# Two mixer and mixture-of-experts layers, then a gated two-attention block

A Trainium2 kernel in Tile, and a series of changes to it. Each change is traced through the code, then its result is given.

For each of two layers the kernel runs a token mixer and then a mixture of 32 experts handled in 11 rounds, and a final block with two attentions and gates follows. The large weight matrices pass through one `queue`: `pump` gives the next load a tag from the list `free`, writes a [128, 2048] tile of that tag from the sync queue, and `done` puts the tag back once the code has used the chunk (a borrowed tag only while `lent` is set). Besides the five `w` slots, the expert chunks borrow slots of `a`, `b`, `y`, `hi`, `lo` and `x` that `lend` adds to `free`. While `x` is lent, the residual lives in `xh` and `xl`. Tile orders the engines by the reads and writes of each tile and by slot release, so the tags chosen while the code is traced decide which load waits for which reader.

## The inputs

The reference program's inputs, by name, type and shape:

~~~text
x: float32 [1, 256, 1024]
positions: int32 [1, 256]
attn_norm: float32 [2, 1024]
w_in: float32 [2, 1024, 2472]
m_conv_w: float32 [2, 4, 768]
m_conv_b: float32 [2, 768]
m_gate_bias: float32 [2, 8]
a_q_norm: float32 [2, 256]
a_kv_norm: float32 [2, 128]
a_w_uq: float32 [2, 256, 576]
a_w_ukv: float32 [2, 128, 768]
a_q_head_norm: float32 [2, 96]
a_k_head_norm: float32 [2, 96]
c_v_norm: float32 [2, 256]
c_w_s: float32 [2, 4, 128, 128]
c_b_s: float32 [2, 4, 128]
mix_out_norm: float32 [2, 1024]
w_out: float32 [2, 1024, 1024]
ffn_norm: float32 [2, 1024]
w_group: float32 [2, 1024, 4]
b_group: float32 [2, 4]
w_expert: float32 [2, 1024, 32]
b_expert: float32 [2, 32]
w1: float32 [2, 32, 1024, 256]
w3: float32 [2, 32, 1024, 256]
w2: float32 [2, 32, 256, 1024]
norm_w_2: float32 [1, 1024]
w_in_2: float32 [1, 1024, 6144]
merge_gate_b_2: float32 [1, 2048]
q_norm_w_2: float32 [1, 64]
k_norm_w_2: float32 [1, 64]
rel_bias_2: float32 [8, 32]
w_up_moba_2: float32 [1, 512, 1024]
w_up_sb_2: float32 [1, 512, 1024]
w_out_2: float32 [1, 1024, 1024]
~~~

## The kernel

This version passes the check below. Parts that the changes do not touch are left out, as marked.

~~~python
import math
from contextlib import ExitStack
import numpy as np
import concourse.bass as bass
import concourse.tile as tile
from concourse import mybir
from concourse._compat import with_exitstack
F32 = mybir.dt.float32
F32R = mybir.dt.float32r
BF = mybir.dt.bfloat16
I32 = mybir.dt.int32
AF = mybir.ActivationFunctionType
OP = mybir.AluOpType
AX = mybir.AxisListType.X
PSUM = bass.MemoryType.PSUM
SP = mybir.EngineType.SP
L = 2
D = 1024
NEG = -1e30
EPS = 1e-6
NE = 32
STATIC = 8
WIDE = 12
SLOTS = 64
ROUNDS = [(64, [a, a + 1]) if a < WIDE else (32, list(range(a, a + 4))) for a in (0, 2, 12, 16, 4, 6, 20, 24, 8, 10, 28)]
NR = len(ROUNDS)
LOADS = (0, 1, 4, 2, 3, 5, 6, 7, 8, 9, 10)
LATE = [e for r in ROUNDS[-2:] for e in r[1]]
N8 = dict(w=5, hi=2, lo=2, h=2, a=6, b=3, y=1, x=1)
N2 = dict(a=2, b=3, c=5)
NPS = dict(acc=4, a=2, b=2)
EARLY = (6, 8, 10)
W_IN_CHUNKS = (256, 256, 256, 256, 200, 192, 192, 96, 256, 256, 256)
W_IN_OFF = [0]
for _c in W_IN_CHUNKS:
    W_IN_OFF.append(W_IN_OFF[-1] + _c)
VC = dict(attn=0, ffn=8, mix=16, conv_w=24, conv_b=56, gate=64, aq=66, akv=68, qh=69, kh=70, bs=71)
NVC = 75
RC = dict(qr=0, kr=32, cv=64, bias=320)
NRC = 356
ORDER2 = (0, 1, 2, 3, 4, 5, 8, 9, 10, 11, 12, 13, 6, 7, 14, 15, 16, 17, 18, 19, 20, 21, 22, 23)
CC = {}
# ... lines 43 to 47 left out
NCC = _o
NKEEP = CC["neg_gt"][0]
# ... lines 50 to 53 left out
    def put(n, a):
        lo, hi = CC[n]
        c[:a.shape[0], lo:hi] = a
# ... lines 57 to 85 left out
def block_kernel(ctx: ExitStack, tc: tile.TileContext, A, out):
    nc = tc.nc
    cp = ctx.enter_context(tc.tile_pool(name="consts", bufs=1))
    bp = ctx.enter_context(tc.tile_pool(name="big", bufs=1))
    sp = ctx.enter_context(tc.tile_pool(name="small", bufs=2))
    pp = ctx.enter_context(tc.tile_pool(name="psum", bufs=4, space=PSUM))
    dp = ctx.enter_context(tc.tile_pool(name="dram", bufs=1, space=bass.MemoryType.DRAM))
    def shaped(v, shape):
        if len(shape) == 3:
            return v.rearrange("p (a b) -> p a b", a=shape[1])
        if len(shape) == 4:
            return v.rearrange("p (a b c) -> p a b c", a=shape[1], b=shape[2])
        return v
    def big(tag, shape, dt=F32, name="b8"):
        n = int(np.prod(shape[1:]))
        assert n <= 2048
        t = bp.tile([128, 2048], dt, name=name, tag=f"b8_{tag}", bufs=N8[tag])
        return shaped(t[:, :n], shape)
    def bigs(tag, *shapes):
        t = bp.tile([128, 2048], F32, name="b8", tag=f"b8_{tag}", bufs=N8[tag])
        o, r = 0, []
        for sh in shapes:
            n = int(np.prod(sh[1:]))
            r.append(shaped(t[:, o:o + n], sh))
            o += n
        assert o <= 2048
        return r
    def mid(tag, shape, dt=F32, name="m2"):
        n = int(np.prod(shape[1:]))
        assert n <= 512
        t = bp.tile([128, 512], dt, name=name, tag=f"m2_{tag}", bufs=N2[tag])
        return shaped(t[:, :n], shape)
    shared = dict(cum="row", slotT="rb", o1="kr", o2="krs", rest="ka_", t8="kb_", slot="krr", wg="cos_qr", lg="sin_qr", lb="cos_kr", ab="sin_kr",
                  key0="ang", key1="kk", sk="qsc", idm="sqk2", perm="ka_", permb="gc", slotp="krs")
    def small(shape, dt=F32, name="t", bufs=1):
        return sp.tile(shape, dt, name=name, tag=shared.get(name, name), bufs=bufs)
    def mm(tag):
        return pp.tile([128, 512], F32, name="mm", tag=f"ps_{tag}", bufs=NPS[tag])
    def acc():
        return mm("acc")
    queue, loaded, nxt, lent = [], {}, [0], [False]
    order, expert = [], {}
    free = ["w"] * N8["w"]
    def late(key, tag):
        return tag in ("x", "hi", "lo") and key[2] in LATE
    def pump():
        while nxt[0] < len(queue):
            key, ap = queue[nxt[0]]
            if callable(ap) and not order:
                break
            fit = [t for t in free if t == "w" or key[0] == "e" and not late(key, t)]
            if not fit:
                break
            tag = max(fit, key=lambda t: t != "w")
            free.remove(tag)
            t = bp.tile([128, 2048], F32, name="w", tag=f"b8_{tag}", bufs=N8[tag])
            if callable(ap):
                ap = ap()
            for part in (slice(0, 1024), slice(1024, 2048)) if nxt[0] == 0 else (slice(0, ap.shape[1]),):
                nc.sync.dma_start(t[:, part], ap[:, part])
            loaded[key] = t[:, :ap.shape[1]], tag
            nxt[0] += 1
    def reclaim():
        free[:] = [t for t in free if t == "w"]
        lent[0] = False
    def lend(tag, n):
        lent[0] = True
        free.extend([tag] * n)
        pump()
    def take(key):
        return loaded[key][0]
    def done(*keys):
        for k in keys:
            t = loaded.pop(k)[1]
            if t == "w" or lent[0]:
                free.append(t)
        pump()
    def following(l):
        if l < L:
            return ("in", l, 0), A["w_in"][l][:, :8 * W_IN_OFF[1]]
        return ("in2", ORDER2[0]), A["w_in_2"][ORDER2[0]]
    def chunk_of(l, e, c):
        def ap():
            if e not in expert:
                expert[e] = nc.values_load(order[0][0:1, e - STATIC:e - STATIC + 1], engines=[SP], min_val=1,
                                           max_val=NE - STATIC)
            return A["w_e"][l, bass.ds(expert[e] + (STATIC - 1), 1), c].rearrange("e p n -> p (e n)")
        return (("e", l, e, c), A["w_e"][l, e, c] if e < STATIC else ap)
    for l in range(L):
        ex = []
        rounds = [ROUNDS[i][1] for i in LOADS]
        for now, before in zip(rounds + [[]], [[]] + rounds):
            for c in range(2):
                ex.extend(chunk_of(l, e, c) for e in now)
            ex.extend(chunk_of(l, e, 2) for e in before)
        for i in range(len(W_IN_CHUNKS)):
            a, b = W_IN_OFF[i], W_IN_OFF[i + 1]
            if l == 0 or i:
                queue.append((("in", l, i), A["w_in"][l][:, 8 * a:8 * b]))
            if i == 1:
                queue.append((("u", l), A["w_u"][l]))
            if i in EARLY:
                queue.append(ex.pop(0))
        queue.extend((("out", l, i), A["w_out"][l][:, i * 2048:(i + 1) * 2048]) for i in range(4))
        ex.insert(len(ex) - 8, following(l + 1))
        queue.extend(ex)
    for i in ORDER2[1:]:
        queue.append((("in2", i), A["w_in_2"][i]))
    for n in ("w_up_a", "w_up_b"):
        for i in range(2):
            queue.append(((n, i), A[n][i]))
    for i in range(4):
        queue.append((("out2", i), A["w_out_2"][i]))
    split_keys = [k for k, _ in queue if k[0] not in "eu"]
    def split(w):
        n = w.shape[1]
        hi = big("hi", [128, n], F32R, name="whi")
        lo = big("lo", [128, n], F32R, name="wlo")
        for s_ in (slice(0, n // 2), slice(n // 2, n)):
            nc.scalar.activation(hi[:, s_], w[:, s_], AF.Copy)
            nc.vector.tensor_sub(lo[:, s_], w[:, s_], hi[:, s_].bitcast(F32))
        return hi, lo
    def bc(ap, axis, n):
        sh = list(ap.shape)
        sh.insert(axis, n)
        return ap.unsqueeze(axis).to_broadcast(sh)
    eng_i = [0]
    def copy(o, i):
        eng_i[0] ^= 1
        if eng_i[0]:
            nc.scalar.activation(o, i, AF.Copy)
        else:
            nc.vector.tensor_copy(o, i)
    def copy_scaled(o, i, s):
        eng_i[0] ^= 1
        if eng_i[0]:
            nc.scalar.activation(o, i, AF.Identity, bias=0.0, scale=s)
        else:
            nc.vector.tensor_scalar(o, i, s, None, op0=OP.mult)
    def load_row(l):
        t = small([128, NRC], name="row", bufs=1)
        (nc.scalar if l else nc.sync).dma_start(t, A["row"][l:l + 1, :].to_broadcast([128, NRC]))
        row.append(t)
    C = cp.tile([128, NKEEP], F32, name="C")
# ... lines 230 to 233 left out
    vec = [cp.tile([128, NVC], F32, name=f"vec{l}") for l in range(L)]
    nc.scalar.dma_start(vec[0], A["vec"][0])
    C0 = big("b", [128, NCC - NKEEP], name="C0")
    pos_i = cp.tile([128, 2], I32, name="pos_i")
    pump()
    v2 = cp.tile([128, NV2], F32, name="v2")
# ... lines 240 to 246 left out
    def cc(n):
        a, b = CC[n]
        return C[:, a:b] if b <= NKEEP else C0[:, a - NKEEP:b - NKEEP]
    ident = cc("ident")
    bfc = {n: cp.tile([128, 128], BF, name=f"bf_{n}") for n in ("ident", "neg_gt", "neg_lt", "neg_ge", "lt")}
    ones = cp.tile([128, 1], F32, name="ones")
    nc.vector.memset(ones, 1.0)
    nident = cp.tile([128, 4], F32, name="nident")
    nc.vector.tensor_scalar(nident[96:100], ident[96:100, 96:100], -1.0, None, op0=OP.mult)
    ones_bf = cp.tile([128, 1], BF, name="ones_bf")
# ... lines 257 to 269 left out
    def rsq(v, scale=1.0, eps=EPS):
        nc.vector.tensor_scalar(v, v, scale, eps, op0=OP.mult, op1=OP.add)
        rsqrt(v)
    dwide = dp.tile([128, 8, 384], F32, name="dwide")
    def bias_lines():
        relx = cp.tile([33, 8], F32, name="relx")
        nc.vector.tensor_copy(relx[:32], v2[:32, V2["rel"]:V2["rel"] + 8])
        nc.vector.memset(relx[32:33], 1.0)
        ps = mm("b")
        nc.tensor.matmul(ps[:8, :384], relx, cc("bucket")[:33], start=True, stop=True)
        line = mid("b", [128, 384], name="line")[:8]
        nc.vector.tensor_copy(line, ps[:8, :384])
        dline = dp.tile([8, 384], F32, name="dline")
        nc.scalar.dma_start(dline, line)
        nc.scalar.dma_start(dwide, bass.AP(tensor=dline.tensor, offset=dline.offset, ap=[[0, 128], [384, 8], [1, 384]]))
    sinT = cp.tile([128, 2, 16], F32, name="sinT")
    cosT = cp.tile([128, 2, 16], F32, name="cosT")
    def rope_tables():
        posf = cp.tile([128, 2], F32, name="posf")
        nc.vector.tensor_copy(posf, pos_i)
        ang = small([128, 2, 16], name="ang", bufs=1)
        for j in range(2):
            nc.vector.tensor_scalar(ang[:, j], cc("freq"), posf[:, j:j + 1], None, op0=OP.mult)
        kk = small([128, 2, 16], name="kk", bufs=1)
        BIG = 1.5 * 2.0 ** 23
        nc.vector.tensor_scalar(kk, ang, 1.0 / (2 * math.pi), BIG, op0=OP.mult, op1=OP.add)
        nc.vector.tensor_scalar(kk, kk, BIG, None, op0=OP.subtract)
        c1 = 6.28125
        c2 = float(np.float32(np.floor((2 * math.pi - c1) * 2 ** 17) / 2 ** 17))
        c3 = 2 * math.pi - c1 - c2
        for cst in (c1, c2, c3):
            nc.vector.scalar_tensor_tensor(ang, kk, -cst, ang, op0=OP.mult, op1=OP.add)
        nc.vector.tensor_scalar(ang, ang, 3.141592, -3.141592, op0=OP.min, op1=OP.max)
        nc.scalar.activation(sinT, ang, AF.Sin)
        nc.scalar.activation(ang, ang, AF.Abs)
        nc.vector.tensor_scalar(ang, ang, -1.0, math.pi / 2, op0=OP.mult, op1=OP.add)
        nc.scalar.activation(cosT, ang, AF.Sin)
    def warm(n):
        ps = mm("b")
        for _ in range(n):
            nc.tensor.matmul(ps, ones_bf.to_broadcast([128, 128]), ones_bf.to_broadcast([128, 512]), start=True, stop=True)
    def add_x(po, scale=None):
        for n in range(2):
            for j in range(2):
                xa = x[:, j, n * 512:(n + 1) * 512]
                if scale is None:
                    nc.vector.tensor_add(xa, xa, po[j][n])
                else:
                    nc.vector.scalar_tensor_tensor(xa, po[j][n], scale, xa, op0=OP.mult, op1=OP.add)
    def square(s4, j, n):
        junk = mid("a", [128, 512], name="junk")
        nc.scalar.activation(junk, x[:, j, n * 512:(n + 1) * 512], AF.Square, scale=1.0 / 32,
                             accum_out=s4[:, j, n:n + 1])
    def norm(s4):
        r = small([128, 2], name="rx", bufs=2)
        nc.vector.scalar_tensor_tensor(r, s4[:, :, 0], EPS, s4[:, :, 1], op0=OP.add, op1=OP.add)
        rsqrt(r)
        return r
    def norm_stats():
        s4 = small([128, 2, 2], name="ss4")
        for n in range(2):
            for j in range(2):
                square(s4, j, n)
        return norm(s4)
    def across(r):
        ps = mm("b")
        for j in range(2):
            nc.tensor.matmul(ps[:, j * 128:(j + 1) * 128], r[:, j:j + 1].to_broadcast([128, 128]), ident, start=True,
                             stop=True)
        rb = small([128, 256], name="rb", bufs=1)
        nc.vector.tensor_copy(rb, ps[:, :256])
        return rb
    def transpose_x(gain):
        hT, lT = big("h", [128, 8, 256], F32R, name="hT"), big("h", [128, 8, 256], F32R, name="lT")
        for k2 in range(4):
            ps = mm("ab"[k2 % 2]).rearrange("p (a b) -> p a b", a=2)
            for a in range(2):
                k = 2 * k2 + a
                for j in range(2):
                    nc.tensor.transpose(ps[:, a, j * 128:(j + 1) * 128], x[:, j, k * 128:(k + 1) * 128], ident)
                hilo(hT[:, k], lT[:, k], ps[:, a], gain[:, k:k + 1])
        return hT, lT
    def hilo(h, l, src, scale):
        nc.scalar.activation(h, src, AF.Identity, bias=0.0, scale=scale)
        nc.vector.scalar_tensor_tensor(l, src, scale, h.bitcast(F32), op0=OP.mult, op1=OP.subtract)
    def mm3(ps, st, mv, first, last):
        nc.tensor.matmul(ps, st[0], mv[0], start=first, stop=False)
        nc.tensor.matmul(ps, st[0], mv[1], start=False, stop=False)
        nc.tensor.matmul(ps, st[1], mv[0], start=False, stop=last)
    def chan(ps, hT, w, c0, n, na=2, K=8):
        for k in range(K):
            for a in range(na):
                mm3(ps[:n, a], [t[:, k, c0 + a * n:c0 + (a + 1) * n] for t in w], [t[:, k] for t in hT],
                    k == 0 and a == 0, k == K - 1 and a == na - 1)
    def tokm(ps, hT, w, n, K=8):
        for k in range(K):
            for j in range(2):
                mm3(ps[:, j], [t[:, k, j * 128:(j + 1) * 128] for t in hT], [t[:, k, :n] for t in w],
                    k == 0 and j == 0, k == K - 1 and j == 1)
    ready = {}
    def prepare(key):
        if key not in ready:
            ready[key] = split(take(key))
            done(key)
    def chunks(key, k):
        prepare(key)
        i = split_keys.index(key) + 1
        if i < len(split_keys) and split_keys[i] in loaded and split_keys[i][:2] == key[:2]:
            prepare(split_keys[i])
        return [t.rearrange("p (k c) -> p k c", k=k) for t in ready.pop(key)]
    def mixer(l):
        if l:
            load_row(l)
        V, R = vec[l], row[l]
        def vc(n, w=1, lo=0, hi=128):
            return V[lo:hi, VC[n]:VC[n] + w]
        def win(i):
            return chunks(("in", l, i), 8)
# ... lines 388 to 518 left out
        for h3 in range(2):
            hs = range(3 * h3, 3 * h3 + 3)
            P = big("a", [128, 3, 384], name="P")
# ... lines 522 to 544 left out
            PT = big("a", [128, 3, 384], name="PT")
# ... lines 546 to 552 left out
        for j in range(2):
            ps = mm("a")[:, :384].rearrange("p (a b) -> p a b", a=6)
            for h in range(6):
                PT = PTs[h // 3][:, h % 3]
# ... lines 557 to 618 left out
        with tc.high_priority(offset=200):
            G = slice(96, 100)
# ... lines 621 to 726 left out
        lend("a", N8["a"] - 1)
        po = [[acc() for n in range(2)] for j in range(2)]
        r_ = Router(l)
        lend("b", N8["b"] - 2)
        def product(i, j, n):
            mm3(po[j][n], [t[:, order[i], j * 128:(j + 1) * 128] for t in (yh, yl)],
                [t[:, i % 2, n * 512:(n + 1) * 512] for t in wo], i == 0, i == 7)
        for i, k in enumerate(order):
            ps = mm("ab"[i % 2])
            for j in range(2):
# ... lines 737 to 739 left out
                wo = chunks(("out", l, i // 2), 2)
            if i < 6:
                for n in range(2):
                    for j in range(2):
                        product(i, j, n)
        lend("y", N8["y"])
        for j in range(2):
            for n in range(2):
                for i in (6, 7):
                    product(i, j, n)
                s_ = slice(n * 512, (n + 1) * 512)
                nc.vector.tensor_add(x[:, j, s_], x[:, j, s_], po[j][n])
                r_.tokens(j, n)
        return r_.route()
    class Router:
        def __init__(self, l):
            self.l = l
            self.rw = mid("c", [128, 8, 36], name="rw")
            nc.scalar.dma_start(self.rw, A["w_r"][l].rearrange("p (k c) -> p k c", k=8))
            g = vec[l][:, VC["ffn"]:VC["ffn"] + 8]
            nc.vector.tensor_mul(self.rw, self.rw, bc(g, 2, 36))
            self.xT = big("a", [128, 8, 256], name="xT")
            self.xh = big("b", [128, 2, D], F32R, name="xh")
            self.xl = big("b", [128, 2, D], F32R, name="xl")
            self.s4 = small([128, 2, 2], name="ss4")
        def tokens(self, j, n):
            if (j, n) == (0, 0):
                self.pl = mm("a")
            xa = x[:, j, n * 512:(n + 1) * 512]
            ps = mm("b").rearrange("p (a b) -> p a b", a=4)
            for k in range(4):
                nc.tensor.transpose(ps[:, k], xa[:, k * 128:(k + 1) * 128], ident)
            square(self.s4, j, n)
            xT = self.xT[:, 4 * n:4 * n + 4, j * 128:(j + 1) * 128]
            if n:
                nc.scalar.activation(xT, ps, AF.Copy)
            else:
                nc.vector.tensor_copy(xT, ps)
            if n:
                for k in range(8):
                    nc.tensor.matmul(self.pl[:, j * 36:(j + 1) * 36], self.xT[:, k, j * 128:(j + 1) * 128], self.rw[:, k],
                                     start=k == 0, stop=k == 7)
            xh, xl = (t[:, j, n * 512:(n + 1) * 512] for t in (self.xh, self.xl))
            nc.scalar.activation(xh, xa, AF.Copy)
            nc.vector.tensor_sub(xl, xa, xh.bitcast(F32))
        def route(self):
            l, xh, xl, pt = self.l, self.xh, self.xl, self.pl
            R = row[l]
            warm(26)
            r = norm(self.s4)
            rh, r2 = small([128, 2], name="r_h"), small([128, 2], name="r_2")
            nc.gpsimd.tensor_scalar(rh, r, 0.5, None, op0=OP.mult)
            nc.gpsimd.tensor_tensor(r2, rh, r, op=OP.mult)
            lend("a", 1)
            t1 = lambda shape, name, dt=F32: small(shape, dt, name=name, bufs=1)
            lg, lb = t1([128, 2, 36], "lg"), t1([128, 2, 36], "lb")
            nc.vector.tensor_mul(lg, pt[:, :72].rearrange("p (j c) -> p j c", j=2), bc(r, 2, 36))
            nc.vector.tensor_add(lb, lg, bc(R[:, RC["bias"]:RC["bias"] + 36], 1, 2))
            e0 = lb[:, :, 4:36].rearrange("p j (g i) -> p j g i", g=4)
            desc4, desc8 = cc("desc4"), cc("desc8")
# ... lines 800 to 802 left out
            def first(dst, vals, m, desc, lead):
                n = vals.shape[-1]
                nc.vector.tensor_reduce(m, vals, AX, OP.max)
                yield
                nc.vector.tensor_tensor(dst, vals, bc(m, lead, n), op=OP.is_equal)
                yield
                d = bc(desc, 1, 2)
                for j in range(2):
                    nc.vector.tensor_mul(dst[:, j], dst[:, j], bc(desc, 1, 4) if lead == 3 else desc)
                yield
                nc.vector.tensor_reduce(m, dst, AX, OP.max)
# ... lines 814 to 816 left out
            def experts_of_groups():
                yield from first(o1, e0, m8, desc8, 3)
                nc.vector.scalar_tensor_tensor(rest.rearrange("p j g i -> p j (g i)"), o1.rearrange("p j g i -> p j (g i)"),
                                               -3e38, lb[:, :, 4:36], op0=OP.mult, op1=OP.add)
                yield
                yield from first(o2, rest, m8, desc8, 3)
# ... lines 823 to 844 left out
            P = one_hot(0, slot)
# ... lines 846 to 887 left out
            for j in range(2):
                nc.vector.tensor_scalar(wg[:, j], a1[:, j], s12[:, j, 0:1], None, op0=OP.mult)
                nc.vector.scalar_tensor_tensor(wg[:, j], a2[:, j], s12[:, j, 1:2], wg[:, j], op0=OP.mult, op1=OP.add)
            whl = t1([128, 2, NR, 10], "whl", F32R)
            rb_ = bc(rh, 2, NR)
            nc.gpsimd.tensor_copy(whl[:, :, :, 0], rb_)
            nc.gpsimd.tensor_tensor(whl[:, :, :, 1], rb_, whl[:, :, :, 0].bitcast(F32), op=OP.subtract)
# ... lines 895 to 897 left out
            nc.vector.tensor_scalar(perm[:, STATIC:], idm[:NE], float(STATIC), cc("place")[:NE], op0=OP.add,
                                    op1=OP.is_equal)
            permb = t1([NE, NE], "permb", BF)
            nc.vector.tensor_copy(permb, perm)
            order[:] = [idm]
            expert.clear()
            lend("hi", N8["hi"])
            lend("lo", N8["lo"])
            lend("x", 1)
            return xh, xl, whl, slot, wg, (perm, permb, k0, sk), P, mci
    def weights_of(whl, w, *pairs):
        for q in pairs:
            rounds = ROUNDS[2 * q:2 * q + 2]
            places = sum((r[1] for r in rounds), [])
            n, m = len(rounds[0][1]), len(rounds)
            v = w[:, :, places[0]:places[-1] + 1].rearrange("p j (i e) -> p j i e", e=n)
            o = whl[:, :, 2 * q:2 * q + m]
            nc.vector.tensor_copy(o[:, :, :, 2:2 + 2 * n:2], v)
            nc.vector.tensor_sub(o[:, :, :, 3:2 + 2 * n:2], v, o[:, :, :, 2:2 + 2 * n:2].bitcast(F32))
    def one_hot(q, by):
        rounds = ROUNDS[2 * q:2 * q + 2]
        n, places = rounds[0][0], sum((r[1] for r in rounds), [])
        P = mid("c", [128, 2, 128 * len(rounds)], F32R, name="P")
        for j in range(2):
            nc.vector.tensor_tensor(P[:, j].rearrange("p (e s) -> p e s", e=len(places)),
                                    bc(cc("iota")[:, :n], 1, len(places)),
                                    bc(by[:, j, places[0]:places[-1] + 1], 2, n), op=OP.is_equal)
        return P
    def experts(l, xh, xl, whl, slot, wg, perms, P0, mci):
        nonlocal x
        perm, permb, key, sk = perms
        g = vec[l][:, VC["ffn"]:VC["ffn"] + 8]
        po = [[acc() for n in range(2)] for j in range(2)]
        Ps, gts, hs = {0: P0}, {}, {}
        X = big("h", [128, 8, 256], name="X")
        yhl = big("h", [128, 2, 2, 512], F32R, name="yhl")
        def onehot(q):
            Ps[q] = one_hot(q, slot if ROUNDS[2 * q][1][0] < STATIC else slots[0])
        def gates(q):
            P = Ps[q]
            rounds = ROUNDS[2 * q:2 * q + 2]
            w, m = rounds[0][0], len(rounds)
            n = 2 + 2 * len(rounds[0][1])
            pg = mm("a")
            for p in range(m):
                for j in range(2):
                    nc.tensor.matmul(pg[:, n * p:n * p + n], P[:, j, p * 128:(p + 1) * 128], whl[:, j, 2 * q + p, :n],
                                     start=j == 0, stop=j == 1)
            gs = small([128, 2, 10], name="gs4", bufs=2)[:, :m, :n]
            nc.vector.tensor_copy(gs, pg[:, :m * n].rearrange("p (q e) -> p q e", q=m))
            gt = gts[q] = small([128, 2, 2], name="gt2", bufs=2)
            nc.vector.tensor_tensor(gt[:, :m, 1], gs[:, :, 0], gs[:, :, 1], op=OP.add)
            for a in range(128 // w):
                s_ = slice(w * a, w * a + w)
                nc.vector.tensor_tensor(gt[s_, :m, 0], gs[s_, :, 2 + 2 * a], gs[s_, :, 3 + 2 * a], op=OP.add)
        def gather(q, k2s=range(4)):
            P = Ps[q]
            n = P.shape[2]
            for k2 in k2s:
                ps = mm("a").rearrange("p (a b) -> p a b", a=2)
                for a in range(2):
# ... lines 959 to 965 left out
                    nc.scalar.activation(X[:, k, :n], ps[:, a, :n], AF.Identity, bias=0.0, scale=g[:, k:k + 1])
        def keys(i):
            return [[("e", l, e, c) for c in range(3)] for e in ROUNDS[i][1]]
        def hidden(i, mid_way):
# ... lines 970 to 984 left out
            nc.vector.scalar_tensor_tensor(h, h, 1.0, ph[:, :256], op0=OP.add, op1=OP.mult)
            nc.vector.scalar_tensor_tensor(h, h, gts[q][:, p, 0:1], ph[:, 256:], op0=OP.mult, op1=OP.mult)
        def turn(i):
            h = hs[i]
            w, places = ROUNDS[i]
            pT = mm("a")
            for c in range(2):
                nc.tensor.transpose(pT[:, c * 128:(c + 1) * 128], h[:, c * 128:(c + 1) * 128], ident)
            by = slots[1] if places[-1] < STATIC else slots[2]
            for a, e in enumerate(places):
                nc.tensor.matmul(pT[w * a:w * a + w, 256:], bfc["ident"][:NE, e:e + 1].to_broadcast([NE, w]), by,
                                 start=True, stop=True)
            hT = mid("b", [128, 256], name="ehT")
            nc.scalar.activation(hT, pT[:, :256], AF.Copy)
            PT = mid("c", [128, 256], F32R, name="ePT")
            nc.vector.tensor_scalar(PT, pT[:, 256:], cc("place" if w == 64 else "place32"), None, op0=OP.is_equal)
            hs[i] = hT, PT
        def outp(i, between):
            hT, PT = hs[i]
            kk_ = keys(i)
            w = ROUNDS[i][0]
            for n in range(2):
                py = mm("ab"[n])
                for c in range(2):
                    for a in range(len(kk_)):
                        nc.tensor.matmul(py[w * a:w * a + w], hT[:, c * 128 + w * a:c * 128 + w * a + w],
                                         take(kk_[a][2])[:, c * 1024 + n * 512:c * 1024 + (n + 1) * 512],
                                         start=c == 0, stop=c == 1)
                nc.scalar.activation(yhl[:, n, 0], py, AF.Copy)
                nc.vector.tensor_sub(yhl[:, n, 1], py, yhl[:, n, 0].bitcast(F32))
                if n:
                    done(*[x[2] for x in kk_])
                    combine(i, 0)
                between(n)
        def combine(i, n):
            PT = hs[i][1]
            for t in range(2):
                for j in range(2):
                    nc.tensor.matmul(po[j][n], PT[:, j * 128:(j + 1) * 128], yhl[:, n, t],
                                     start=i == 0 and t == 0, stop=i == NR - 1 and t == 1)
        def prepare_four(q, n):
            if n:
                gates(q)
            gather(q, (2 * n, 2 * n + 1))
# ... lines 1029 to 1037 left out
        def arrange_places():
            ps = mm("a")
            for j in range(2):
                nc.tensor.matmul(ps[:, j * NE:(j + 1) * NE], slots[1][:, j * 128:(j + 1) * 128], permb, start=True,
                                 stop=True)
            slots[0] = small([128, 2, NE], name="slotp")
            nc.vector.tensor_copy(slots[0].rearrange("p j e -> p (j e)"), ps[:, :2 * NE])
            ps = mm("a")
            nc.tensor.matmul(ps[:NE, :256], permb, slots[1], start=True, stop=True)
            nc.scalar.activation(slots[2], ps[:NE, :256], AF.Copy)
        def arrange_weights():
            pt = mm("a")
            for j in range(2):
                nc.tensor.transpose(pt[:NE, j * 128:(j + 1) * 128], wg[:, j], ident)
            wgT = mid("b", [128, 256], name="wgT")[:NE]
            nc.scalar.activation(wgT, pt[:NE, :256], AF.Copy)
            ps = mm("a")
            for j in range(2):
                nc.tensor.matmul(ps[:, j * NE:(j + 1) * NE], wgT[:, j * 128:(j + 1) * 128], perm, start=True, stop=True)
            weights_of(whl, ps[:, :2 * NE].rearrange("p (j e) -> p j e", j=2), *range(1, (NR + 1) // 2))
        for i in range(NR):
            q, p = divmod(i, 2)
            last = 2 * q + 2 >= NR
            if i == NR - 2:
                x = big("x", [128, 2, D], name="x")
                for j in range(2):
                    nc.vector.tensor_add(x[:, j], xh[:, j].bitcast(F32), xl[:, j].bitcast(F32))
            def mid_way():
                if i > 1:
                    combine(i - 2, 1)
                if i:
                    turn(i - 1)
                (arrange_places, arrange_weights, lambda: None)[min(i, 2)]()
            hidden(i, mid_way)
            if i == NR - 1:
                reclaim()
                prepare(following(l + 1)[0])
            if p == 0 and not last:
                onehot(q + 1)
            if i:
                outp(i - 1, (lambda n: prepare_four(q + 1, n)) if p and not last else lambda n: None)
        combine(NR - 2, 1)
        most = nc.values_load(mci[0:1, 0:1], min_val=0, max_val=1 << 14)
        tc.no_sync_barrier()
        tc.mark_branch_hint_location(f"fits{l}", hint=0, engines=[mybir.EngineType.PE])
        turn(NR - 1)
        outp(NR - 1, lambda n: None)
        combine(NR - 1, 1)
        overflow(l, xh, xl, whl, slot, wg, key, sk, most)
        tc.no_sync_barrier()
        add_x(po)
    def overflow(l, xh, xl, whl, slot, wg, key, sk, most):
        g = vec[l][:, VC["ffn"]:VC["ffn"] + 8]
        with tc.If(most > SLOTS * 32 + 31, label=f"fits{l}"):
            cap = mid("a", [128, NE], name="cap")
            nc.vector.memset(cap, float(SLOTS))
            nc.vector.tensor_scalar(cap[:, STATIC:], key, sk[:, WIDE - STATIC - 1:WIDE - STATIC], 32.0, op0=OP.is_ge,
                                    op1=OP.mult)
            nc.vector.tensor_scalar(cap[:, STATIC:], cap[:, STATIC:], 32.0, None, op0=OP.add)
            whi = mid("a", [128, 2, NE], F32R, name="whi")
            nc.vector.tensor_copy(whi, wg)
# ... lines 1099 to 1103 left out
            per = dp.tile([NE, 128, 6], F32, name=f"per{l}")
            nc.sync.dma_start(per.rearrange("e p c -> p e c"), pk)
            with tc.For_i(0, NE, 1) as e:
# ... lines 1107 to 1116 left out
                for part in range(256 // SLOTS):
                    if part:
                        nc.vector.tensor_scalar(c6[:, 0:2], c6[:, 0:2], -float(SLOTS), None, op0=OP.add)
                    P = mid("c", [128, 2, SLOTS], F32R, name="Px")
# ... lines 1121 to 1128 left out
                    X = mid("b", [128, 8, SLOTS], name="Xx")
# ... lines 1130 to 1152 left out
                    PT = mid("c", [128, 256], F32R, name="PTx")[:SLOTS]
# ... lines 1154 to 1171 left out
    def moe(l, *routed):
        experts(l, *routed)
        order.clear()
    def second():
# ... lines 1176 to 1184 left out
        def win2(i):
            return chunks(("in2", i), 8)
# ... lines 1187 to 1189 left out
        def tok512(i, dst):
            for c in range(2):
                w = win2(i + c)
                ps = acc().rearrange("p (a b) -> p a b", a=2)
                tokm(ps, hT, w, 256)
                for j in range(2):
                    copy_scaled(dst[:, j, c * 256:(c + 1) * 256], ps[:, j], r[:, j:j + 1])
# ... lines 1197 to 1222 left out
        def plain(i, dst, scale=1.0):
            for c in range(2):
                w = win2(i + c)
                ps = acc().rearrange("p (a b) -> p a b", a=2)
                chan(ps, hT, w, 0, 128)
                nc.vector.scalar_tensor_tensor(dst[:, 2 * c:2 * c + 2], ps, scale, rb2, op0=OP.mult, op1=OP.mult)
        qk = big("a", [128, 2, 1024], name="qk").rearrange("p i (c t) -> p i c t", c=4)
        qa = normed(0, 0)
        ka = normed(2, 1)
        va, vb = bigs("y", [128, 2, 512], [128, 2, 512])
        tok512(4, va)
        with tc.high_priority(offset=200):
            oa, ob = bigs("a", [128, 4, 256], [128, 4, 256])
            for h2 in range(4):
                po = mm("a")
                for a in range(2):
                    h = 2 * h2 + a
                    pr = slice(64 * a, 64 * a + 64)
                    ps = mm("a")
                    nc.tensor.matmul(ps[:, 0:128], qa[pr, h2, 0:128], ka[pr, h2, 0:128], start=True, stop=True)
                    nc.tensor.matmul(ps[:, 128:384], qa[pr, h2, 128:256], ka[pr, h2], start=True, stop=True)
                    S = mid("c", [128, 384], name="S2")
                    m = small([128, 4], name="m2", bufs=2)
                    nc.vector.tensor_add(S[:, 0:128], ps[:, 0:128], bias[:, h, 128:256])
                    nc.vector.tensor_add(S[:, 128:384], ps[:, 128:384], bias[:, h])
                    nc.vector.tensor_reduce(m[:, 0:1], S[:, 0:128], AX, OP.max)
                    nc.vector.tensor_reduce(m[:, 1:2], S[:, 128:384], AX, OP.max)
                    nc.vector.tensor_scalar(m[:, 0:2], m[:, 0:2], -1.0, None, op0=OP.mult)
                    for j, sl in ((0, slice(0, 128)), (1, slice(128, 384))):
                        nc.scalar.activation(S[:, sl], S[:, sl], AF.Exp, bias=m[:, j:j + 1],
                                             accum_out=m[:, 2 + j:3 + j])
                    nc.vector.reciprocal(m[:, 2:4], m[:, 2:4])
                    for j, sl in ((0, slice(0, 128)), (1, slice(128, 384))):
                        nc.vector.tensor_scalar(S[:, sl], S[:, sl], m[:, 2 + j:3 + j], None, op0=OP.mult)
                    pt = mm("a")
                    for i in range(3):
                        nc.tensor.transpose(pt[:, i * 128:(i + 1) * 128], S[:, i * 128:(i + 1) * 128], ident)
                    PT = mid("b", [128, 384], name="PT2")
                    nc.vector.tensor_copy(PT, pt[:, :384])
                    nc.tensor.matmul(po[pr, 0:256], va[:, 0, h * 64:(h + 1) * 64], PT[:, 0:256], start=True, stop=False)
                    nc.tensor.matmul(po[pr, 128:256], va[:, 1, h * 64:(h + 1) * 64], PT[:, 256:384], start=False,
                                     stop=True)
                copy(oa[:, h2], po[:, :256])
        def silu_gate(i, o):
            ohl = big("b", [128, 2, 1024], F32R, name="ohl")
            oh, ol = (ohl[:, t].rearrange("p (c t) -> p c t", c=4) for t in range(2))
            for c in range(2):
                w = win2(i + c)
                ps = acc().rearrange("p (a b) -> p a b", a=2)
                chan(ps, hT, w, 0, 128)
                t = mid("a", [128, 2, 256], name="gt")
                s_ = slice(2 * c, 2 * c + 2)
                z = mid("a", [128, 2, 256], name="gz")
                nc.vector.tensor_mul(z, ps, rb2)
                nc.scalar.activation(t, z, AF.Tanh, scale=0.5)
                nc.vector.scalar_tensor_tensor(t, t, 1.0, z, op0=OP.add, op1=OP.mult)
                nc.vector.scalar_tensor_tensor(o[:, s_], t, 0.5, o[:, s_], op0=OP.mult, op1=OP.mult)
                nc.scalar.activation(oh[:, s_], o[:, s_], AF.Copy)
                nc.vector.tensor_sub(ol[:, s_], o[:, s_], oh[:, s_].bitcast(F32))
            return oh, ol
        qb, kb = bigs("b", [128, 4, 256], [128, 4, 256])
        plain(8, qb, scale=0.125)
        plain(10, kb)
        tok512(12, vb)
        with tc.high_priority(offset=200):
            zs = []
            for g in range(2):
                e, z = big("a", [128, 4, 384], name="sb_e"), big("a", [128, 4, 384], name="sb_z")
                for i in range(4):
                    h = 4 * g + i
                    pr, h2 = slice(64 * (h % 2), 64 * (h % 2) + 64), h // 2
                    pz = mm("b")
                    nc.tensor.matmul(pz[:, 0:256], kb[pr, h2, 0:128], qb[pr, h2], start=True, stop=True)
                    nc.tensor.matmul(pz[:, 256:384], kb[pr, h2, 128:256], qb[pr, h2, 128:256], start=True, stop=True)
                    nc.scalar.activation(e[:, i], pz[:, :384], AF.Abs)
                    copy(z[:, i], pz[:, :384])
                nc.scalar.activation(e, e, AF.Exp, scale=-1.0)
                zs.append((e, z))
            for e, z in zs:
                nc.scalar.activation(e, e, AF.Ln, bias=1.0)
                nc.vector.scalar_tensor_tensor(e, z, 0.0, e, op0=OP.max, op1=OP.add)
                for c in (0, 256):
                    nc.vector.tensor_mul(e[:, :, c:c + 128], e[:, :, c:c + 128], bc(lt, 1, 4))
            for h2 in range(4):
                sp_, z = (t[:, 2 * (h2 % 2):2 * (h2 % 2) + 2] for t in zs[h2 // 2])
                shl = big("a", [128, 2, 2, 384], F32R, name="sb_hl")
                nc.scalar.activation(shl[:, 0], sp_, AF.Copy)
                nc.vector.tensor_sub(shl[:, 1], sp_, shl[:, 0].bitcast(F32))
                p0, p1 = mm("b").rearrange("p (a b) -> p a b", a=2), mm("b")[:, :256].rearrange("p (a b) -> p a b", a=2)
                for i in range(2):
                    nc.tensor.matmul(p0, tri_r, shl[:, i, :, 0:256], start=i == 0, stop=False)
                    nc.tensor.matmul(p0[:, :, 128:256], neg_r, shl[:, i, :, 256:384], start=False, stop=False)
                    nc.tensor.matmul(p1, tri_r, shl[:, i, :, 256:384], start=i == 0, stop=False)
                neg2 = bc(bfc["neg_ge"], 1, 2)
                nc.tensor.matmul(p0[:, :, 0:128], bfc["ident"], neg2, start=False, stop=True)
                nc.tensor.matmul(p1, bfc["ident"], neg2, start=False, stop=True)
                nc.vector.tensor_add(z[:, :, 0:256], z[:, :, 0:256], p0)
                nc.vector.tensor_add(z[:, :, 256:384], z[:, :, 256:384], p1)
                nc.scalar.activation(z, z, AF.Exp)
                po = mm("b")
                for a in range(2):
                    h = 2 * h2 + a
                    pr = slice(64 * a, 64 * a + 64)
                    nc.tensor.matmul(po[pr, 0:256], vb[:, 0, h * 64:(h + 1) * 64], z[:, a, 0:256], start=True, stop=False)
                    nc.tensor.matmul(po[pr, 128:256], vb[:, 1, h * 64:(h + 1) * 64], z[:, a, 256:384], start=False,
                                     stop=True)
                copy(ob[:, h2], po[:, :256])
        oa = silu_gate(6, oa)
        ob = silu_gate(14, ob)
        hb = small([128, 16], name="hb", bufs=1)
        nc.vector.tensor_scalar(hb, v2[:, V2["gb"]:V2["gb"] + 16], 0.5, None, op0=OP.mult)
        gl = [big("a", [128, 8, 256], name="gl") for _ in range(2)]
        for c in range(8):
# ... lines 1336 to 1343 left out
        yh, yl = big("h", [128, 8, 256], F32R, name="yh"), big("h", [128, 8, 256], F32R, name="yl")
        for br, (o, name) in enumerate(((oa, "w_up_a"), (ob, "w_up_b"))):
            for half in range(2):
                w = chunks((name, half), 4)
# ... lines 1348 to 1362 left out
            def product(a, j, n):
                k = 2 * i + a
                mm3(po[j][n], [t[:, k, j * 128:(j + 1) * 128] for t in (yh, yl)],
                    [t[:, a, n * 512:(n + 1) * 512] for t in w], k == 0, k == 7)
# ... lines 1367 to 1384 left out
def pack(I):
    f = lambda a: np.asarray(a)
    c = np.ascontiguousarray
    A = {"consts": consts_array()}
    A["x"] = c(f(I["x"])[0])
    A["pos"] = c(f(I["positions"])[0])
    def kp(w):
        return w.reshape(-1, 128, w.shape[1]).transpose(1, 0, 2)
# ... lines 1393 to 1404 left out
    W = np.empty((L, 128, 8 * 2472), np.float32)
# ... lines 1406 to 1428 left out
    for l in range(L):
        def put(n, a, lo=0):
            vec[l][lo:lo + a.shape[0], VC[n]:VC[n] + a.shape[1]] = a
        put("attn", f(I["attn_norm"])[l].reshape(8, 128).T)
# ... lines 1433 to 1449 left out
    v2[:, V2["qn"]] = np.tile(f(I["q_norm_w_2"])[0], 2)
    v2[:, V2["kn"]] = np.tile(f(I["k_norm_w_2"])[0], 2)
# ... lines 1452 to 1458 left out
def kernel(**inputs):
# ... lines 1460 to 1464 left out
    A = {n[3:]: nc.dram_tensor(n, a.shape, mybir.dt.from_np(a.dtype), kind="ExternalInput").ap()
         for n, a in arrays.items()}
    out = nc.dram_tensor("out", (256, D), F32, kind="ExternalOutput").ap()
# ... lines 1468 to 1472 left out
~~~

## The check

Each version is built for the chip and then run in the instruction-level simulator with its race detector on. The run must end, and the outputs must be finite and agree with the reference within bounds. A version can fail by a data race (a PSUM bank conflict among them), a semaphore race, a deadlock, NaN or inf, wrong values, a read of memory that it has not written, or a refusal by the build. The simulator fills memory that was never written with NaN and refuses most reads of bytes that still belong to an earlier tile. Tile gives a tile its slot at its first write; tiles of one tag take their slots in the order in which the code first writes them, while other ready work may be reordered; a deadlock over slots is found when the kernel is built.

## Change 1, to the kernel above

~~~diff
--- before.py
+++ after.py
@@ -126,17 +126,18 @@
     queue, loaded, nxt, lent = [], {}, [0], [False]
     order, expert = [], {}
     free = ["w"] * N8["w"]
+    brief = [None]
     def late(key, tag):
-        return tag in ("x", "hi", "lo") and key[2] in LATE
+        return tag in ("x", "hi", "lo") and key[2] in LATE and key[3] == 2
     def pump():
         while nxt[0] < len(queue):
             key, ap = queue[nxt[0]]
             if callable(ap) and not order:
                 break
-            fit = [t for t in free if t == "w" or key[0] == "e" and not late(key, t)]
+            fit = [t for t in free if t == "w" or key[0] == "e" and not late(key, t) and (t != "h" or key == brief[0])]
             if not fit:
                 break
-            tag = max(fit, key=lambda t: t != "w")
+            tag = max(fit, key=lambda t: (t == "h", t != "w"))
             free.remove(tag)
             t = bp.tile([128, 2048], F32, name="w", tag=f"b8_{tag}", bufs=N8[tag])
             if callable(ap):
~~~

The change adds a `brief` key that alone may use an `h` entry of `free`, and limits `late` to the third chunk of each expert in `LATE`. Two things are to be checked: whether a `LATE` chunk placed in `x` never stands in a circular wait with the `x` tile written at `i == NR - 2`, and whether chunks in `hi` and `lo` are released before `prepare(following(l + 1)[0])` needs those slots.

`late` now bars `x`, `hi` and `lo` only to chunk 2 of rounds 9 and 10; their chunks 0 and 1 may enter. `free` is given 18 entries: 5 `w`, 6 `a`, 1 `b`, 1 `y`, 2 `hi`, 2 `lo`, 1 `x`. When round 9 starts, 26 experts' chunks 0 and 1 and 24 experts' chunk 2 have been used, 76 in all, which leaves room for 94 loads. The six barred chunks end the layer's list; the 90 others and `following`, served with a `w` in round 8, make 91. So no chunk takes `x` behind the tile of `x = big("x", [128, 2, D], name="x")`. A chunk already there is read by `hidden`, which works on `X` and weights; the `tensor_add` waits one way.

In `hi` and `lo`, chunks of the last two rounds are read by `hidden(9)` and `hidden(10)`, all others by `outp(8)` or earlier. These reads precede `prepare(following(l + 1)[0])` and need none of its tiles. `outp(9)` and `outp(10)` follow it, and their chunk 2 is barred.

Verdict: it passes the check.

Result: the version passed the check.

## Change 2, on top of change 1

~~~diff
--- before.py
+++ after.py
@@ -744,6 +744,7 @@
                     for j in range(2):
                         product(i, j, n)
         lend("y", N8["y"])
+        brief[0] = ("e", l, 1, 1)
         for j in range(2):
             for n in range(2):
                 for i in (6, 7):
@@ -751,6 +752,11 @@
                 s_ = slice(n * 512, (n + 1) * 512)
                 nc.vector.tensor_add(x[:, j, s_], x[:, j, s_], po[j][n])
                 r_.tokens(j, n)
+        lend("h", 1)
+        lend("a", 1)
+        lend("hi", N8["hi"])
+        lend("lo", N8["lo"])
+        lend("x", 1)
         return r_.route()
     class Router:
         def __init__(self, l):
@@ -1001,6 +1007,9 @@
             nc.vector.tensor_scalar(PT, pT[:, 256:], cc("place" if w == 64 else "place32"), None, op0=OP.is_equal)
             hs[i] = hT, PT
         def outp(i, between):
+            nonlocal yhl
+            if i == 0:
+                yhl = big("h", [128, 2, 2, 512], F32R, name="yhl")
             hT, PT = hs[i]
             kk_ = keys(i)
             w = ROUNDS[i][0]
@@ -1059,10 +1068,6 @@
         for i in range(NR):
             q, p = divmod(i, 2)
             last = 2 * q + 2 >= NR
-            if i == NR - 2:
-                x = big("x", [128, 2, D], name="x")
-                for j in range(2):
-                    nc.vector.tensor_add(x[:, j], xh[:, j].bitcast(F32), xl[:, j].bitcast(F32))
             def mid_way():
                 if i > 1:
                     combine(i - 2, 1)
~~~

The change lends `h`, `a`, `hi`, `lo` and `x` before `route`, allocates `yhl` in `outp` at round 0, and drops the rebuild of `x` from `xh` and `xl`. Two things are to be checked: whether the entries in `free` match the slots each tag can give, and whether the `x` that `add_x` updates still owns its slot and holds the residual.

Before `route`, `lend` has now put 6 `a`, 2 `hi`, 2 `lo` and 1 `x` into `free`, as many as those tags give. `route` still lends again, so 7, 4, 4 and 2 entries are handed out. The `h` entry suits only `("e", l, 1, 1)`, which already sits in an `a`, so it stays unused.

`N8["x"]` is 1, and the residual holds that slot. With the rebuild gone, the name `x` stays bound to this tile, and `add_x(po)` at the end of `experts` still executes `nc.vector.tensor_add(xa, xa, po[j][n])` on it. Once `order` is set, `free` reads `h`, `lo`, `x`, `a`, `hi`, `hi`: `("e", 0, 12, 0)` takes `lo` and `("e", 0, 13, 0)` takes `x`.

That load waits for the residual's release, the release waits for `add_x`, `add_x` for `po`, `po` for `combine(2, n)`, and that for `hidden(2)`, which needs the chunk. With one slot the circle is closed. The surplus entries stand behind this `x` in `free`, so their loads come later.

Verdict: it deadlocks.

Result: the version deadlocked.

~~~text
DeadlockException: Deadlock detected!
Tile w_1783 (needed by I-1794, InstDMACopy from kernel.py::146) is waiting for a slot of tag 'b8_x' of pool 'big' (bufs=1); all of that tag's slots are held by x_71.
If the tiles on a line above must be live at the same time, raise bufs= for their tag or give some of them another tag.
  line 1474, in kernel: with _tile.TileContext(nc) as tc:
~~~

## Change 3, on top of change 1

~~~diff
--- before.py
+++ after.py
@@ -22,9 +22,10 @@
 STATIC = 8
 WIDE = 12
 SLOTS = 64
-ROUNDS = [(64, [a, a + 1]) if a < WIDE else (32, list(range(a, a + 4))) for a in (0, 2, 12, 16, 4, 6, 20, 24, 8, 10, 28)]
+ROUNDS = [(64, [a, a + 1]) if a < WIDE else (32, list(range(a, a + 4))) for a in (0, 2, 12, 16, 4, 6, 8, 10, 20, 24, 28)]
 NR = len(ROUNDS)
 LOADS = (0, 1, 4, 2, 3, 5, 6, 7, 8, 9, 10)
+BRIEF = 15
 LATE = [e for r in ROUNDS[-2:] for e in r[1]]
 N8 = dict(w=5, hi=2, lo=2, h=2, a=6, b=3, y=1, x=1)
 N2 = dict(a=2, b=3, c=5)
@@ -158,7 +159,7 @@
     def done(*keys):
         for k in keys:
             t = loaded.pop(k)[1]
-            if t == "w" or lent[0]:
+            if t == "w" or lent[0] and t != "h":
                 free.append(t)
         pump()
     def following(l):
@@ -179,6 +180,7 @@
             for c in range(2):
                 ex.extend(chunk_of(l, e, c) for e in now)
             ex.extend(chunk_of(l, e, 2) for e in before)
+        ex.insert(BRIEF, ex.pop(3))
         for i in range(len(W_IN_CHUNKS)):
             a, b = W_IN_OFF[i], W_IN_OFF[i + 1]
             if l == 0 or i:
@@ -309,14 +311,12 @@
         ps = mm("b")
         for _ in range(n):
             nc.tensor.matmul(ps, ones_bf.to_broadcast([128, 128]), ones_bf.to_broadcast([128, 512]), start=True, stop=True)
-    def add_x(po, scale=None):
+    def add_x(po):
         for n in range(2):
-            for j in range(2):
-                xa = x[:, j, n * 512:(n + 1) * 512]
-                if scale is None:
-                    nc.vector.tensor_add(xa, xa, po[j][n])
-                else:
-                    nc.vector.scalar_tensor_tensor(xa, po[j][n], scale, xa, op0=OP.mult, op1=OP.add)
+            for c in range(0, 512, 256):
+                for j in range(2):
+                    xa = x[:, j, n * 512 + c:n * 512 + c + 256]
+                    nc.vector.tensor_add(xa, xa, po[j][n][:, c:c + 256])
     def square(s4, j, n):
         junk = mid("a", [128, 512], name="junk")
         nc.scalar.activation(junk, x[:, j, n * 512:(n + 1) * 512], AF.Square, scale=1.0 / 32,
@@ -744,6 +744,7 @@
                     for j in range(2):
                         product(i, j, n)
         lend("y", N8["y"])
+        brief[0] = ("e", l, 1, 1)
         for j in range(2):
             for n in range(2):
                 for i in (6, 7):
@@ -751,6 +752,11 @@
                 s_ = slice(n * 512, (n + 1) * 512)
                 nc.vector.tensor_add(x[:, j, s_], x[:, j, s_], po[j][n])
                 r_.tokens(j, n)
+        lend("h", 1)
+        lend("a", 1)
+        lend("hi", N8["hi"])
+        lend("lo", N8["lo"])
+        lend("x", 1)
         return r_.route()
     class Router:
         def __init__(self, l):
@@ -791,7 +797,6 @@
             rh, r2 = small([128, 2], name="r_h"), small([128, 2], name="r_2")
             nc.gpsimd.tensor_scalar(rh, r, 0.5, None, op0=OP.mult)
             nc.gpsimd.tensor_tensor(r2, rh, r, op=OP.mult)
-            lend("a", 1)
             t1 = lambda shape, name, dt=F32: small(shape, dt, name=name, bufs=1)
             lg, lb = t1([128, 2, 36], "lg"), t1([128, 2, 36], "lb")
             nc.vector.tensor_mul(lg, pt[:, :72].rearrange("p (j c) -> p j c", j=2), bc(r, 2, 36))
@@ -902,9 +907,7 @@
             nc.vector.tensor_copy(permb, perm)
             order[:] = [idm]
             expert.clear()
-            lend("hi", N8["hi"])
-            lend("lo", N8["lo"])
-            lend("x", 1)
+            pump()
             return xh, xl, whl, slot, wg, (perm, permb, k0, sk), P, mci
     def weights_of(whl, w, *pairs):
         for q in pairs:
@@ -929,9 +932,8 @@
         perm, permb, key, sk = perms
         g = vec[l][:, VC["ffn"]:VC["ffn"] + 8]
         po = [[acc() for n in range(2)] for j in range(2)]
-        Ps, gts, hs = {0: P0}, {}, {}
+        Ps, gts, hs, yhl = {0: P0}, {}, {}, None
         X = big("h", [128, 8, 256], name="X")
-        yhl = big("h", [128, 2, 2, 512], F32R, name="yhl")
         def onehot(q):
             Ps[q] = one_hot(q, slot if ROUNDS[2 * q][1][0] < STATIC else slots[0])
         def gates(q):
@@ -1001,6 +1003,9 @@
             nc.vector.tensor_scalar(PT, pT[:, 256:], cc("place" if w == 64 else "place32"), None, op0=OP.is_equal)
             hs[i] = hT, PT
         def outp(i, between):
+            nonlocal yhl
+            if i == 0:
+                yhl = big("h", [128, 2, 2, 512], F32R, name="yhl")
             hT, PT = hs[i]
             kk_ = keys(i)
             w = ROUNDS[i][0]
@@ -1059,10 +1064,6 @@
         for i in range(NR):
             q, p = divmod(i, 2)
             last = 2 * q + 2 >= NR
-            if i == NR - 2:
-                x = big("x", [128, 2, D], name="x")
-                for j in range(2):
-                    nc.vector.tensor_add(x[:, j], xh[:, j].bitcast(F32), xl[:, j].bitcast(F32))
             def mid_way():
                 if i > 1:
                     combine(i - 2, 1)
@@ -1073,10 +1074,13 @@
             if i == NR - 1:
                 reclaim()
                 prepare(following(l + 1)[0])
+                x = big("x", [128, 2, D], name="x")
+                nc.vector.tensor_add(x[:, 0], xh[:, 0].bitcast(F32), xl[:, 0].bitcast(F32))
             if p == 0 and not last:
                 onehot(q + 1)
             if i:
                 outp(i - 1, (lambda n: prepare_four(q + 1, n)) if p and not last else lambda n: None)
+        nc.vector.tensor_add(x[:, 1], xh[:, 1].bitcast(F32), xl[:, 1].bitcast(F32))
         combine(NR - 2, 1)
         most = nc.values_load(mci[0:1, 0:1], min_val=0, max_val=1 << 14)
         tc.no_sync_barrier()
~~~

The change reorders `ROUNDS`, moves one chunk to position `BRIEF`, lends slots before `route`, allocates `yhl` at round 0, and rebuilds `x` in halves from the last round. Two things are to be checked: whether chunk `("e", l, 1, 1)` in `h` is loaded before `hidden(0)` and released before `yhl` is written, and whether the lent `x` slot is free for the new `x`, complete before `add_x`.

`ex.insert(BRIEF, ex.pop(3))` makes `("e", l, 1, 1)` the last chunk ahead of the first one whose load is a callable. After the three `EARLY` pops twelve chunks precede it, and twelve entries serve them: 2 `w` back from the `out` chunks, 6 `a`, 1 `b`, 1 `y`, 2 `hi`. `key == brief[0]` refuses them `h`, so the chunk takes `h` before `route` and is loaded ahead of `hidden(0)`. Tag `h` has 2 slots: this chunk, then `X`. `yhl` is the third tile, first written by `outp(0)` in round 1; it waits for the chunk's reads in `hidden(0)`, which need no `yhl`.

The old `x` is last read in `tokens`, by the transposes, `square` and the writes of `xh` and `xl`, so the lent slot comes free without any expert. `late` keeps chunk 2 of rounds 9 and 10 out of `x`; every other chunk is read by `hidden(10)`, `outp(8)` or earlier. These stand before the new `x`, and `reclaim()` has dropped `x` from `free`. `x[:, 0]` is written in round 10 and `x[:, 1]` after the loop, both before `add_x(po)`.

Verdict: it passes the check.

Result: the version passed the check.

## Change 4, on top of change 3

~~~diff
--- before.py
+++ after.py
@@ -1239,13 +1239,13 @@
         with tc.high_priority(offset=200):
             oa, ob = bigs("a", [128, 4, 256], [128, 4, 256])
             for h2 in range(4):
-                po = mm("a")
-                for a in range(2):
+                prs = [slice(0, 64), slice(64, 128)]
+                pss, PTs = [mm("a") for _ in prs], []
+                for cols, keys, queries in ((slice(0, 128),) * 3, (slice(128, 384), slice(0, 256), slice(128, 256))):
+                    for ps, pr in zip(pss, prs):
+                        nc.tensor.matmul(ps[:, cols], qa[pr, h2, queries], ka[pr, h2, keys], start=True, stop=True)
+                for a, ps in enumerate(pss):
                     h = 2 * h2 + a
-                    pr = slice(64 * a, 64 * a + 64)
-                    ps = mm("a")
-                    nc.tensor.matmul(ps[:, 0:128], qa[pr, h2, 0:128], ka[pr, h2, 0:128], start=True, stop=True)
-                    nc.tensor.matmul(ps[:, 128:384], qa[pr, h2, 128:256], ka[pr, h2], start=True, stop=True)
                     S = mid("c", [128, 384], name="S2")
                     m = small([128, 4], name="m2", bufs=2)
                     nc.vector.tensor_add(S[:, 0:128], ps[:, 0:128], bias[:, h, 128:256])
@@ -1262,11 +1262,14 @@
                     pt = mm("a")
                     for i in range(3):
                         nc.tensor.transpose(pt[:, i * 128:(i + 1) * 128], S[:, i * 128:(i + 1) * 128], ident)
-                    PT = mid("b", [128, 384], name="PT2")
-                    nc.vector.tensor_copy(PT, pt[:, :384])
-                    nc.tensor.matmul(po[pr, 0:256], va[:, 0, h * 64:(h + 1) * 64], PT[:, 0:256], start=True, stop=False)
-                    nc.tensor.matmul(po[pr, 128:256], va[:, 1, h * 64:(h + 1) * 64], PT[:, 256:384], start=False,
-                                     stop=True)
+                    PTs.append(mid("b", [128, 384], name="PT2"))
+                    nc.vector.tensor_copy(PTs[a], pt[:, :384])
+                po = mm("a")
+                for j, cols, queries in ((0, slice(0, 256), slice(0, 256)), (1, slice(256, 384), slice(128, 256))):
+                    for a, pr in enumerate(prs):
+                        h = 2 * h2 + a
+                        nc.tensor.matmul(po[pr, queries], va[:, j, h * 64:(h + 1) * 64], PTs[a][:, cols], start=j == 0,
+                                         stop=j == 1)
                 copy(oa[:, h2], po[:, :256])
         def silu_gate(i, o):
             ohl = big("b", [128, 2, 1024], F32R, name="ohl")
@@ -1325,12 +1328,11 @@
                 nc.vector.tensor_add(z[:, :, 256:384], z[:, :, 256:384], p1)
                 nc.scalar.activation(z, z, AF.Exp)
                 po = mm("b")
-                for a in range(2):
-                    h = 2 * h2 + a
-                    pr = slice(64 * a, 64 * a + 64)
-                    nc.tensor.matmul(po[pr, 0:256], vb[:, 0, h * 64:(h + 1) * 64], z[:, a, 0:256], start=True, stop=False)
-                    nc.tensor.matmul(po[pr, 128:256], vb[:, 1, h * 64:(h + 1) * 64], z[:, a, 256:384], start=False,
-                                     stop=True)
+                for j, cols, queries in ((0, slice(0, 256), slice(0, 256)), (1, slice(256, 384), slice(128, 256))):
+                    for a, pr in enumerate(prs):
+                        h = 2 * h2 + a
+                        nc.tensor.matmul(po[pr, queries], vb[:, j, h * 64:(h + 1) * 64], z[:, a, cols], start=j == 0,
+                                         stop=j == 1)
                 copy(ob[:, h2], po[:, :256])
         oa = silu_gate(6, oa)
         ob = silu_gate(14, ob)
~~~

The change interleaves the two heads of each pair in the first attention's score and value matmuls and in the second attention's value matmuls. Two things are to be checked: whether each half of `po` keeps its written bits when the other half's `start` matmul runs between its own two, and whether the two `ps_a` slots serve `pss`, `pt` and `po` in first-write order without a circular wait.

Each value matmul has 64 stationary columns, so with `prs` it writes partitions 0 to 63 or 64 to 127 of `po`, quadrants 0 and 1 or 2 and 3. The order is head 0 with `start`, head 1 with `start`, then both with `start=j == 0` false. The Trainium skill's PSUM page says that a starting matmul clears bits over the bank only in the quadrants it writes. Head 1's start therefore leaves head 0's bits set, and columns 128 to 256 accumulate. This holds for `z[:, a, cols]` too.

`NPS["a"]` is 2, and first writes run `pss[0]`, `pss[1]`, `pt`, `pt`, `po`. The first `pt` takes the slot of `pss[0]`, free after its two `tensor_add` reads; the second takes that of `pss[1]`, free after its own. `po` takes a `pt` slot, free after the copy into `PTs[a]`. The next pair needs the other `pt` copied and `copy(oa[:, h2], po[:, :256])` done. Each release depends only on earlier code. Two `PT2` tiles fit the three slots of `m2_b`.

Verdict: it passes the check.

Result: the version passed the check.

## Change 5, on top of change 3

~~~diff
--- before.py
+++ after.py
@@ -1239,13 +1239,13 @@
         with tc.high_priority(offset=200):
             oa, ob = bigs("a", [128, 4, 256], [128, 4, 256])
             for h2 in range(4):
-                po = mm("a")
-                for a in range(2):
+                prs = [slice(0, 64), slice(64, 128)]
+                pss, PTs = [mm("a") for _ in prs], []
+                for cols, keys, queries in ((slice(0, 128),) * 3, (slice(128, 384), slice(0, 256), slice(128, 256))):
+                    for ps, pr in zip(pss, prs):
+                        nc.tensor.matmul(ps[:, cols], qa[pr, h2, queries], ka[pr, h2, keys], start=True, stop=True)
+                for a, ps in enumerate(pss):
                     h = 2 * h2 + a
-                    pr = slice(64 * a, 64 * a + 64)
-                    ps = mm("a")
-                    nc.tensor.matmul(ps[:, 0:128], qa[pr, h2, 0:128], ka[pr, h2, 0:128], start=True, stop=True)
-                    nc.tensor.matmul(ps[:, 128:384], qa[pr, h2, 128:256], ka[pr, h2], start=True, stop=True)
                     S = mid("c", [128, 384], name="S2")
                     m = small([128, 4], name="m2", bufs=2)
                     nc.vector.tensor_add(S[:, 0:128], ps[:, 0:128], bias[:, h, 128:256])
@@ -1262,11 +1262,14 @@
                     pt = mm("a")
                     for i in range(3):
                         nc.tensor.transpose(pt[:, i * 128:(i + 1) * 128], S[:, i * 128:(i + 1) * 128], ident)
-                    PT = mid("b", [128, 384], name="PT2")
-                    nc.vector.tensor_copy(PT, pt[:, :384])
-                    nc.tensor.matmul(po[pr, 0:256], va[:, 0, h * 64:(h + 1) * 64], PT[:, 0:256], start=True, stop=False)
-                    nc.tensor.matmul(po[pr, 128:256], va[:, 1, h * 64:(h + 1) * 64], PT[:, 256:384], start=False,
-                                     stop=True)
+                    PTs.append(mid("b", [128, 384], name="PT2"))
+                    nc.vector.tensor_copy(PTs[a], pt[:, :384])
+                po = mm("a")
+                for j, cols, queries in ((0, slice(0, 256), slice(0, 256)), (1, slice(256, 384), slice(128, 256))):
+                    for a, pr in enumerate(prs):
+                        h = 2 * h2 + a
+                        nc.tensor.matmul(po[pr, queries], va[:, j, h * 64:(h + 1) * 64], PTs[a][:, cols], start=j == 0,
+                                         stop=j == 1)
                 copy(oa[:, h2], po[:, :256])
         def silu_gate(i, o):
             ohl = big("b", [128, 2, 1024], F32R, name="ohl")
@@ -1293,14 +1296,16 @@
             zs = []
             for g in range(2):
                 e, z = big("a", [128, 4, 384], name="sb_e"), big("a", [128, 4, 384], name="sb_z")
-                for i in range(4):
-                    h = 4 * g + i
-                    pr, h2 = slice(64 * (h % 2), 64 * (h % 2) + 64), h // 2
-                    pz = mm("b")
-                    nc.tensor.matmul(pz[:, 0:256], kb[pr, h2, 0:128], qb[pr, h2], start=True, stop=True)
-                    nc.tensor.matmul(pz[:, 256:384], kb[pr, h2, 128:256], qb[pr, h2, 128:256], start=True, stop=True)
-                    nc.scalar.activation(e[:, i], pz[:, :384], AF.Abs)
-                    copy(z[:, i], pz[:, :384])
+                for i in (0, 2):
+                    h2 = 2 * g + i // 2
+                    pzs = [mm("b") for a in range(2)]
+                    for cols, keys, queries in ((slice(0, 256), slice(0, 128), slice(0, 256)),
+                                                (slice(256, 384), slice(128, 256), slice(128, 256))):
+                        for pz, pr in zip(pzs, prs):
+                            nc.tensor.matmul(pz[:, cols], kb[pr, h2, keys], qb[pr, h2, queries], start=True, stop=True)
+                    for a, pz in enumerate(pzs):
+                        nc.scalar.activation(e[:, i + a], pz[:, :384], AF.Abs)
+                        copy(z[:, i + a], pz[:, :384])
                 nc.scalar.activation(e, e, AF.Exp, scale=-1.0)
                 zs.append((e, z))
             for e, z in zs:
@@ -1325,12 +1330,11 @@
                 nc.vector.tensor_add(z[:, :, 256:384], z[:, :, 256:384], p1)
                 nc.scalar.activation(z, z, AF.Exp)
                 po = mm("b")
-                for a in range(2):
-                    h = 2 * h2 + a
-                    pr = slice(64 * a, 64 * a + 64)
-                    nc.tensor.matmul(po[pr, 0:256], vb[:, 0, h * 64:(h + 1) * 64], z[:, a, 0:256], start=True, stop=False)
-                    nc.tensor.matmul(po[pr, 128:256], vb[:, 1, h * 64:(h + 1) * 64], z[:, a, 256:384], start=False,
-                                     stop=True)
+                for j, cols, queries in ((0, slice(0, 256), slice(0, 256)), (1, slice(256, 384), slice(128, 256))):
+                    for a, pr in enumerate(prs):
+                        h = 2 * h2 + a
+                        nc.tensor.matmul(po[pr, queries], vb[:, j, h * 64:(h + 1) * 64], z[:, a, cols], start=j == 0,
+                                         stop=j == 1)
                 copy(ob[:, h2], po[:, :256])
         oa = silu_gate(6, oa)
         ob = silu_gate(14, ob)
~~~

The change interleaves the two heads of each pair in the score and value matmuls of both attentions in `second`, holding two score tiles at once. Two things are to be checked: whether `pss`, `pt` and `po` in `ps_a`, and `pzs` in `ps_b`, get their two slots without a circular wait, and whether a `start` matmul on one half of `po` leaves the other half's written bits intact.

In the first attention `ps_a` has 2 slots, and the first writes run `pss[0]`, `pss[1]`, `pt`, `pt`, `po`. Each `pt` replaces a score tile already read by its two `tensor_add` lines into `S`; `po` replaces a `pt` already copied into `PTs[a]`; the next pair needs the second copy and `copy(oa[:, h2], po[:, :256])`. In the second attention `pzs` fills both `ps_b` slots. Each `pz` is read by the `AF.Abs` activation and by `copy(z[:, i + a], pz[:, :384])`, whose targets `e` and `z` take their `a` slots in the same order as before the change, so the next pair gets both slots. No reader depends on a later tile. The indices agree: `h2 = 2 * g + i // 2` and `prs[a]` name head `4 * g + i + a`.

The value matmuls start head 0 on partitions 0 to 63, then head 1 on 64 to 127 of the same bank. By the Trainium skill's PSUM page a start clears bits only in the quadrants it writes, here 2 and 3 for head 1. Head 0's bits stay set, so its `j == 1` matmul adds in columns 128 to 256.

Verdict: it passes the check.

Result: the version passed the check.

## Change 6, to the kernel above

~~~diff
--- before.py
+++ after.py
@@ -1058,10 +1058,6 @@
         for i in range(NR):
             q, p = divmod(i, 2)
             last = 2 * q + 2 >= NR
-            if i == NR - 2:
-                x = big("x", [128, 2, D], name="x")
-                for j in range(2):
-                    nc.vector.tensor_add(x[:, j], xh[:, j].bitcast(F32), xl[:, j].bitcast(F32))
             def mid_way():
                 if i > 1:
                     combine(i - 2, 1)
@@ -1072,6 +1068,8 @@
             if i == NR - 1:
                 reclaim()
                 prepare(following(l + 1)[0])
+                x = big("x", [128, 2, D], name="x")
+                nc.vector.tensor_add(x[:, 0], xh[:, 0].bitcast(F32), xl[:, 0].bitcast(F32))
             if p == 0 and not last:
                 onehot(q + 1)
             if i:
~~~

The change moves the allocation of `x` from the start of round `NR - 2` to after `prepare` in round `NR - 1`, and there adds `xh` and `xl` into `x[:, 0]`. Two things are to be checked: whether any expert chunk in the `x` slot has had its last read before the new `x` is written, and whether both halves of `x` are written before `add_x` reads them.

`late` refuses `x` to every chunk of the experts in `LATE`, which are those of rounds 9 and 10. A chunk in the `x` slot therefore belongs to rounds 0 to 8, and its last read stands in `outp(8)`, during round 9, or earlier. `reclaim()` then strips `x` from `free`, so no load of this layer follows in that tag. The new tile gets the single slot at its first write in round 10, after all those reads.

The removed loop wrote `x[:, j]` for `j` = 0 and 1. The added `nc.vector.tensor_add(x[:, 0], xh[:, 0].bitcast(F32), xl[:, 0].bitcast(F32))` covers 1024 of the 2048 columns per partition. `add_x(po)` then takes `n` = 0: for `j` = 0 it reads written columns, but for `j` = 1 `nc.vector.tensor_add(xa, xa, po[j][n])` reads `x[:, 1, 0:512]`. Those bytes were last written by the expert chunk that held the slot before, and the simulator refuses most reads of bytes of an earlier tile, this one by `tensor_add` among them. On a chip, expert weights would stand in for half of the residual, so the values would be wrong there too.

Verdict: it reads memory that it has not written, or goes out of bounds.

Result: the version read memory that it had not written, or went out of bounds.

~~~text
RuntimeError: Attempt to read data for sbuf tensor x_3214 (id: 360) accessed memory that's potentially conflicting with
  - w_2821 (line 141, id: 323)
~~~
